# A change to a kernel

A Trainium2 kernel in Tile. Each change is traced through the code before it is run; then its result is given, and at the end why.

## The inputs

From the reference program:

~~~python
D_MODEL = 2048
BATCH = 1
SEQ = 256
DEPTH = 2
N_A_LAYERS = DEPTH // 2
N_B_LAYERS = DEPTH - N_A_LAYERS
CHUNK = 128
A_EXPAND = 2
A_WIDTH = A_EXPAND * D_MODEL
A_GROUPS = 8
A_GROUP_DIM = A_WIDTH // A_GROUPS
B_HEADS = 16
B_HEAD_DIM = D_MODEL // B_HEADS
B_WIDTH = B_HEADS * B_HEAD_DIM
Q_BLOCK = 128
DN_ALPHA = (2.0 * DEPTH) ** 0.25
DN_BETA = (8.0 * DEPTH) ** -0.25
LN_EPS = 1e-5
kernel_name = "yoco_gmlp_stickbreaking_deepnorm"
_drawn_inputs = setup_inputs
def setup_inputs(seed: int = 0) -> dict:
    key = jax.random.key(seed)
    ks = jax.random.split(key, 16)
    f32 = jnp.float32
    x = jax.random.normal(ks[0], (BATCH, SEQ, D_MODEL), f32)
    a_w_in = jax.random.normal(ks[1], (N_A_LAYERS, D_MODEL, 3 * A_WIDTH), f32) * D_MODEL ** -0.5
    a_b_in = 0.02 * jax.random.normal(ks[2], (N_A_LAYERS, 3 * A_WIDTH), f32)
    a_vln_g = 1.0 + 0.02 * jax.random.normal(ks[3], (N_A_LAYERS, A_WIDTH), f32)
    a_vln_b = 0.02 * jax.random.normal(ks[4], (N_A_LAYERS, A_WIDTH), f32)
    a_w_s = jax.random.normal(ks[5], (N_A_LAYERS, A_GROUPS, CHUNK, CHUNK), f32) * CHUNK ** -0.5
    a_b_s = 1.0 + 0.02 * jax.random.normal(ks[6], (N_A_LAYERS, A_GROUPS, CHUNK), f32)
    a_w_out = jax.random.normal(ks[7], (N_A_LAYERS, A_WIDTH, D_MODEL), f32) * (A_WIDTH ** -0.5 * DN_BETA)
    kv_w = jax.random.normal(ks[8], (D_MODEL, 2 * B_WIDTH), f32) * D_MODEL ** -0.5
    b_w_in = jax.random.normal(ks[9], (N_B_LAYERS, D_MODEL, 2 * B_WIDTH), f32) * D_MODEL ** -0.5
    b_w_out = jax.random.normal(ks[10], (N_B_LAYERS, B_WIDTH, D_MODEL), f32) * (B_WIDTH ** -0.5 * DN_BETA)
    ln_g = 1.0 + 0.02 * jax.random.normal(ks[11], (DEPTH, D_MODEL), f32)
    ln_b = 0.02 * jax.random.normal(ks[12], (DEPTH, D_MODEL), f32)
    return {"x": x, "a_w_in": a_w_in, "a_b_in": a_b_in, "a_vln_g": a_vln_g, "a_vln_b": a_vln_b,
            "a_w_s": a_w_s, "a_b_s": a_b_s, "a_w_out": a_w_out, "kv_w": kv_w,
            "b_w_in": b_w_in, "b_w_out": b_w_out, "ln_g": ln_g, "ln_b": ln_b}
def setup_inputs(seed=0):
    import zlib
    import numpy as np
    out = dict(_drawn_inputs(seed))
    spreads = {}
    factors = {'a_b_in': 8.0, 'a_vln_g': 8.0, 'a_vln_b': 8.0, 'a_b_s': 8.0}
    for name, (base, spread) in spreads.items():
        noise = np.random.default_rng([zlib.crc32(name.encode()), seed]).standard_normal(out[name].shape)
        drawn = base * np.exp(spread * noise) if base else spread * noise
        out[name] = __import__('jax').numpy.asarray(drawn.astype(out[name].dtype))
    for name, factor in factors.items():
        out[name] = (out[name] * factor).astype(out[name].dtype)
    return out
~~~

## The kernel

This version passes the check below.

~~~python
from contextlib import ExitStack
from itertools import zip_longest
import concourse.bass as bass
import concourse.tile as tile
from concourse import mybir
from concourse.masks import make_identity
from concourse._compat import with_exitstack
F32 = mybir.dt.float32
F32R = mybir.dt.float32r
AF = mybir.ActivationFunctionType
ALU = mybir.AluOpType
PSUM = bass.MemoryType.PSUM
P = 128
D = 2048
S = 256
NTOK = S // P
AW = 4096
G = 8
NT = 512
KD = D // P
KA = AW // P
HEADS = 16
HPT = NT // P
ALPHA = 4.0 ** 0.25
EPS = 1e-5
SCALE = float(P) ** -0.5
CK = 2
WB = 5
HPINS = {6: (0, 1)}
TAIL = 7
HEAD = 7
ACT_M = (1, 3)
PINS = {4: (0, 1), 5: (2, 3)}
WARM = 5
@with_exitstack
def trunk_kernel(ctx, tc, x, xT, w_in, b_in, vln_g, vln_b, w_sT, b_sT, w_out, kv_w, bw_in, bw_out, ln_g, ln_b, ln_gT, ln_bT, out):
    nc = tc.nc
    lead = ctx.enter_context(tc.tile_pool(name="lead", bufs=1))
    wraw = ctx.enter_context(tc.tile_pool(name="wraw", bufs=4))
    wspl = ctx.enter_context(tc.tile_pool(name="wspl", bufs=WB))
    big = ctx.enter_context(tc.tile_pool(name="big", bufs=26))
    bcp = ctx.enter_context(tc.tile_pool(name="bcp", bufs=3))
    const = ctx.enter_context(tc.tile_pool(name="const", bufs=1))
    small = ctx.enter_context(tc.tile_pool(name="small", bufs=4))
    ps_acc = ctx.enter_context(tc.tile_pool(name="ps_acc", bufs=4, space=PSUM))
    ps_aux = ctx.enter_context(tc.tile_pool(name="ps_aux", bufs=4, space=PSUM))
    uid = [0]
    def nm(s):
        uid[0] += 1
        return f"{s}_{uid[0]}"
    def big_tile(shape, dt, s):
        return big.tile(shape, dt, tag="big", name=nm(s))
    def aux(s):
        return ps_aux.tile([P, NT], F32, tag="aux", name=nm(s))
    last_w = []
    def bcast(row, q=nc.gpsimd, after=None):
        t = bcp.tile([P, NT], F32, tag="bc", name=nm("bc"))
        d = q.dma_start(t, row.partition_broadcast(P))
        if after:
            order(after, d)
        return t
    def split(hi, lo, src):
        h = nc.scalar.copy(hi, src)
        return h, nc.vector.tensor_tensor(out=lo, in0=src, in1=hi.bitcast(F32), op=ALU.subtract)
    def order(*ins):
        for a, b in zip(ins, ins[1:]):
            tc.add_manual_dep(b.ins, a.ins.name,
                              mybir.DependencyInfo(mybir.DependencyClass.NoSync, mybir.DependencyReason.DATA),
                              reason="issue order")
    def mm3(acc, ah, al, bh, bl, start, stop, **kw):
        first = nc.tensor.matmul(acc, lhsT=ah, rhs=bh, start=start, stop=False, **kw)
        nc.tensor.matmul(acc, lhsT=ah, rhs=bl, start=False, stop=False, **kw)
        nc.tensor.matmul(acc, lhsT=al, rhs=bh, start=False, stop=stop, **kw)
        return first
    lead.tile([P, P - P // 4], F32, name="pad")
    xTh = lead.tile([P, KD, S], F32R, name="xTh")
    xTl = lead.tile([P, KD, S], F32R, name="xTl")
    ident = lead.tile([P, P], F32, name="ident")
    ntri = lead.tile([P, P], F32R, name="ntri")
    nones = lead.tile([P, P], F32R, name="nones")
    tri_f = lead.tile([P, P], F32, name="tri_f")
    make_identity(nc, ident)
    zrow = big_tile([P, 512], F32, "zrow")
    nc.vector.memset(zrow, 0.0)
    eps_t = const.tile([P, 1], F32, name="eps_t")
    nc.vector.memset(eps_t, EPS)
    lut = small.tile([P, 1], F32, tag="lut", name="lut", bufs=1)
    nc.scalar.activation(lut, eps_t, AF.Gelu_apprx_tanh)
    wz = big_tile([P, 512], F32R, "wz")
    nc.vector.tensor_copy(wz, zrow)
    warm = aux("warm")
    for i in range(WARM):
        nc.tensor.matmul(warm[:, 0:512], lhsT=wz[:, 0:P], rhs=wz, start=(i == 0), stop=(i == WARM - 1))
    def load_chunk(wv, c, col0, spill=False, ahead=None):
        r = wraw.tile([P, CK, NT], F32, tag="raw", name=nm("raw"))
        src = wv[:, c * CK : (c + 1) * CK, col0 : col0 + NT]
        if not ahead:
            last_w[:] = [nc.sync.dma_start(r, src)]
        if spill:
            wh, wl = big_tile([P, CK, NT], F32R, "wh"), big_tile([P, CK, NT], F32R, "wl")
        else:
            wh = wspl.tile([P, CK, NT], F32R, tag="wh", name=nm("wh"))
            wl = wspl.tile([P, CK, NT], F32R, tag="wl", name=nm("wl"))
        if ahead:
            steps = []
            for j in range(CK):
                x_split = ahead(j - CK)
                nc.sync.dma_start(r[:, j, :], src[:, j, :])
                steps += [split(wh[:, j, :], wl[:, j, :], r[:, j, :]), x_split]
            for engine in zip(*steps):
                order(*engine)
        else:
            split(wh, wl, r)
        return wh, wl
    def gemm(w, col0, nk, stat, evac, tail=0, head=0, ahead=None, halves=False, cuts=1, after=None):
        w_ = NT // cuts
        accs = [ps_acc.tile([P, w_ if tok else NT], F32, tag="acc", name=nm("acc")) for tok in range(NTOK)]
        wv = w.rearrange("(k p) n -> p k n", p=P)
        nch = nk // CK
        wh, wl = [None] * nch, [None] * nch
        def load(c):
            halve = halves and c == 0
            if ahead and not halve:
                ahead(c)
            wh[c], wl[c] = load_chunk(wv, c, col0, spill=nch - tail <= c < nch - WB or c < head - WB, ahead=ahead if halve else None)
        full = [(slice(0, NT), accs[0])], [(slice(0, w_), accs[1])]
        for i in range(1, cuts):
            full[1].append((slice(i * w_, (i + 1) * w_), ps_aux.tile([P, w_], F32, tag="aux", name=nm("acc"))))
        def use(c, toks, pieces=full):
            first = None
            for j in range(CK):
                k = c * CK + j
                sh, sl = stat(k)
                for tok in toks:
                    ts = slice(tok * P, (tok + 1) * P)
                    for cs, acc in pieces[tok]:
                        m = mm3(acc, sh[:, ts], sl[:, ts], wh[c][:, j, cs], wl[c][:, j, cs],
                                start=(k == 0), stop=(k == nk - 1))
                        first = first or m
            return first
        both = list(range(NTOK))
        for c in range(head):
            if c < head - WB:
                load(c)
            else:
                with tc.issue_after(after[0][0] if c < 6 else after[1][0]):
                    load(c)
            first = use(c, [0])
            for m in HPINS.get(c, ()):
                order(after[1][1][m], first)
        for c in range(head):
            use(c, [1])
        for c in range(head, nch - tail):
            load(c)
            use(c, both)
        for c in range(nch - tail, nch):
            load(c)
            use(c, [0])
        if tail:
            pins = evac(0, accs[0]) or {}
            for cs, acc in full[1]:
                for c in range(nch - tail, nch):
                    first = use(c, [1], (None, [(cs, acc)]))
                    for t in pins.get(c - (nch - tail), ()):
                        order(t, first)
                evac(1, acc, cs)
        else:
            for tok in both:
                evac(tok, accs[tok])
    def rsqrt_var(mv, s, fill=None):
        ve = small.tile([P, 1], F32, tag="ve", name=nm("ve"))
        nc.vector.tensor_scalar(out=ve, in0=mv[:, 1:2], scalar1=EPS, scalar2=None, op0=ALU.add)
        sd = small.tile([P, 1], F32, tag="sd", name=nm("sd"))
        nc.scalar.activation(sd, ve, AF.Sqrt)
        y0 = small.tile([P, 1], F32, tag="y0", name=nm("y0"))
        fillers = fill() if fill else []
        chain = [nc.vector.reciprocal(y0, sd)]
        t = small.tile([P, 1], F32, tag="nt", name=nm("nt"))
        chain.append(nc.vector.tensor_scalar(out=t, in0=y0, scalar1=y0, scalar2=ve, op0=ALU.mult, op1=ALU.mult))
        t2 = small.tile([P, 1], F32, tag="nt2", name=nm("nt2"))
        chain.append(nc.vector.tensor_scalar(out=t2, in0=t, scalar1=-0.5, scalar2=1.5, op0=ALU.mult, op1=ALU.add))
        y1 = small.tile([P, 1], F32, tag="y1", name=nm(s))
        chain.append(nc.vector.tensor_tensor(out=y1, in0=y0, in1=t2, op=ALU.mult))
        order(*[i for pair in zip_longest(fillers, chain) for i in pair if i is not None])
        return y1, chain[-1]
    def aggregate(stats, s, fill=None):
        mv = small.tile([P, 2], F32, tag="mv", name=nm("mv"))
        nc.vector.bn_aggr(mv, stats)
        return mv, *rsqrt_var(mv, s, fill and (lambda: fill(mv)))
    def ln_apply(dst, src, mv, rstd, g, b):
        nc.vector.scalar_tensor_tensor(out=dst, in0=src, scalar=mv[:, 0:1], in1=g, op0=ALU.subtract, op1=ALU.mult)
        nc.vector.scalar_tensor_tensor(out=dst, in0=dst, scalar=rstd, in1=b, op0=ALU.mult, op1=ALU.add)
    xTv = xT.rearrange("(k p) t -> p k t", p=P)
    def load_xT(a, b, q):
        xr = big_tile([P, b - a, S], F32, "xTr")
        q.dma_start(xr, xTv[:, a:b, :])
        for i in range(a, b, 2):
            e = min(i + 2, b)
            done = split(xTh[:, i:e, :], xTl[:, i:e, :], xr[:, i - a : e - a, :])
        return done
    def xstat(k):
        return xTh[:, k, :], xTl[:, k, :]
    def x_ahead(c):
        if c < 0:
            return load_xT(c + CK, c + CK + 1, nc.scalar)
        else:
            load_xT(c * CK, (c + 1) * CK, nc.sync)
    vt = []
    vstats = const.tile([P, NTOK, G, 6], F32, name="vstats")
    for n in range(G):
        v = big_tile([P, NTOK, NT], F32, "v")
        vt.append(v)
        bias = []
        def ahead(c, n=n, bias=bias):
            if n == 0 and c < 0:
                return x_ahead(c)
            if n == 0:
                x_ahead(c)
            if c == 5:
                bias.append(bcast(b_in[AW + n * NT : AW + (n + 1) * NT], nc.sync, after=last_w[0]))
        def evac_v(tok, acc, v=v, bias=bias, n=n):
            nc.vector.tensor_tensor(out=v[:, tok, :], in0=acc, in1=bias[0], op=ALU.add)
            nc.scalar.activation(v[:, tok, :], v[:, tok, :], AF.Gelu_apprx_tanh)
            nc.vector.bn_stats(vstats[:, tok, n, :], v[:, tok, :])
        gemm(w_in, AW + n * NT, KD, xstat, evac_v, ahead=ahead, halves=n == 0)
    wsh = big_tile([P, G, P], F32R, "wsh")
    wsl = big_tile([P, G, P], F32R, "wsl")
    wsr = big_tile([P, G, P], F32, "wsr")
    nc.sync.dma_start(wsr, w_sT.rearrange("g s t -> s g t"))
    nc.gpsimd.affine_select(out=wsr, in_=wsr, pattern=[[0, G], [1, P]], base=0, channel_multiplier=-1,
                            compare_op=ALU.is_ge, fill=0.0)
    split(wsh, wsl, wsr)
    bs = const.tile([P, G], F32, name="bs")
    nc.sync.dma_start(bs, b_sT)
    vmv, vrs = [], []
    for tok in range(NTOK):
        m, r, _ = aggregate(vstats[:, tok, :, :], f"vrs{tok}")
        m2 = const.tile([P, 2], F32, name=f"vmv{tok}")
        r2 = const.tile([P, 1], F32, name=f"vrstd{tok}")
        nc.vector.tensor_copy(m2, m)
        nc.vector.tensor_copy(r2, r)
        vmv.append(m2)
        vrs.append(r2)
    zTh, zTl = [], []
    for n in range(G):
        gam = bcast(vln_g[n * NT : (n + 1) * NT])
        bet = bcast(vln_b[n * NT : (n + 1) * NT])
        v = vt[n]
        vh = big_tile([P, NTOK, NT], F32R, "vh")
        vl = big_tile([P, NTOK, NT], F32R, "vl")
        for tok in range(NTOK):
            ln_apply(v[:, tok, :], v[:, tok, :], vmv[tok], vrs[tok], gam, bet)
            split(vh[:, tok, :], vl[:, tok, :], v[:, tok, :])
        u = big_tile([P, NTOK, NT], F32, "u")
        ubias = bcast(b_in[n * NT : (n + 1) * NT])
        gt = big_tile([P, NTOK, NT], F32, "g")
        gbias = bcast(b_in[2 * AW + n * NT : 2 * AW + (n + 1) * NT])
        u_last = n % 2 == 1
        def gate(tok, gt=gt, u=u):
            nc.vector.tensor_tensor(out=gt[:, tok, :], in0=gt[:, tok, :], in1=u[:, tok, :], op=ALU.mult)
        def evac_u(tok, acc, u=u, bias=ubias, vh=vh, vl=vl, n=n, last=u_last):
            nc.vector.tensor_tensor(out=u[:, tok, :], in0=acc, in1=bias, op=ALU.add)
            nc.scalar.activation(u[:, tok, :], u[:, tok, :], AF.Gelu_apprx_tanh)
            mp = aux("mix")
            mm3(mp, wsh[:, n, :], wsl[:, n, :], vh[:, tok, :], vl[:, tok, :], True, True)
            nc.vector.scalar_tensor_tensor(out=u[:, tok, :], in0=mp, scalar=bs[:, n : n + 1], in1=u[:, tok, :],
                                           op0=ALU.add, op1=ALU.mult)
            if last:
                gate(tok)
        def evac_g(tok, acc, gt=gt, bias=gbias, last=not u_last):
            nc.vector.tensor_tensor(out=gt[:, tok, :], in0=acc, in1=bias, op=ALU.add)
            nc.scalar.activation(gt[:, tok, :], gt[:, tok, :], AF.Silu)
            if last:
                gate(tok)
        parts = [(n * NT, evac_u), (2 * AW + n * NT, evac_g)]
        for col0, evac in parts[::-1] if u_last else parts:
            gemm(w_in, col0, KD, xstat, evac)
        zh = big_tile([P, HPT, S], F32R, "zh")
        zl = big_tile([P, HPT, S], F32R, "zl")
        zTh.append(zh)
        zTl.append(zl)
        for half in range(2):
            tp = aux("ztp")
            for kk in range(2):
                for tok in range(NTOK):
                    c = (2 * half + kk) * P
                    nc.tensor.transpose(out=tp[:, (kk * NTOK + tok) * P : (kk * NTOK + tok + 1) * P],
                                        in_=gt[:, tok, c : c + P], identity=ident)
            hs = slice(2 * half, 2 * half + 2)
            split(zh[:, hs, :], zl[:, hs, :], tp.rearrange("p (k t) -> p k t", k=2))
    def residual_gemm(w, nk, stat, rt, layer, finish, fill=None, cuts=1):
        groups = 3 + cuts
        stats = [small.tile([P, groups, 6], F32, tag=f"st{tok}{cuts}", name=nm("st"), bufs=1) for tok in range(NTOK)]
        gb = []
        for n in range(4):
            last = n == 3
            def evac(tok, acc, cs=slice(0, NT), n=n, last=last):
                r = rt[n][:, tok, cs]
                with tc.high_priority():
                    nc.vector.scalar_tensor_tensor(out=r, in0=r, scalar=ALPHA, in1=acc, op0=ALU.mult, op1=ALU.add)
                    if last and cuts > 1 and tok == 0:
                        for i in range(cuts):
                            nc.vector.bn_stats(stats[tok][:, n + i, :], rt[n][:, tok, i * NT // cuts : (i + 1) * NT // cuts])
                    else:
                        nc.vector.bn_stats(stats[tok][:, n + cs.start * cuts // NT, :], r)
                    if last and cs.stop == NT:
                        mv, rstd, ins = aggregate(stats[tok], "lrs", fill and (lambda mv: fill(tok, mv, gb)))
                        return finish(tok, mv, rstd, gb, ins)
            if last:
                for m in range(4):
                    cs = slice(m * NT, (m + 1) * NT)
                    lt = big_tile([P, 2, NT], F32, "lgb")
                    g, b = lt[:, 0, :], lt[:, 1, :]
                    nc.gpsimd.dma_start(g, ln_g[layer, cs].partition_broadcast(P))
                    nc.gpsimd.dma_start(b, ln_b[layer, cs].partition_broadcast(P))
                    gb.append((g, b))
            gemm(w, n * NT, nk, stat, evac, tail=TAIL if last else 0, cuts=cuts if last else 1)
        return gb
    xv = x.rearrange("(c p) n -> p c n", p=P)
    rt = []
    for n in range(4):
        r = big_tile([P, NTOK, NT], F32, "r")
        nc.gpsimd.dma_start(r, xv[:, :, n * NT : (n + 1) * NT])
        rt.append(r)
    gT = const.tile([P, KD], F32, name="gT")
    bT = const.tile([P, KD], F32, name="bT")
    nc.gpsimd.dma_start(gT, ln_gT)
    nc.gpsimd.dma_start(bT, ln_bT)
    anchor = []
    def center(tok, mv, gb, m):
        r = rt[m][:, tok, :]
        return nc.vector.scalar_tensor_tensor(out=r, in0=r, scalar=mv[:, 0:1], in1=gb[m][0], op0=ALU.subtract, op1=ALU.mult)
    def fill1(tok, mv, gb):
        return [center(tok, mv, gb, m) for m in range(1)]
    def finish1(tok, mv, rstd, gb, ins):
        last = []
        anchor.append((ins.ins, last))
        for m in range(4):
            r = rt[m][:, tok, :]
            g, b = gb[m]
            with tc.issue_after(ins.ins):
                if m in ACT_M:
                    nc.vector.tensor_scalar(out=r, in0=r, scalar1=mv[:, 0:1], scalar2=rstd, op0=ALU.subtract, op1=ALU.mult)
                else:
                    if m >= 1:
                        center(tok, mv, gb, m)
                    nc.vector.scalar_tensor_tensor(out=r, in0=r, scalar=rstd, in1=b, op0=ALU.mult, op1=ALU.add)
            tp = aux("xtp")
            for kk in range(4):
                c = slice(kk * P, (kk + 1) * P)
                t = nc.tensor.transpose(out=tp[:, c], in_=r[:, c], identity=ident)
            last.append(t)
            if m in ACT_M:
                xf = bcp.tile([P, NT], F32, tag="bc", name=nm("xf"))
                for kk in range(4):
                    c, k = slice(kk * P, (kk + 1) * P), 4 * m + kk
                    nc.scalar.activation(xf[:, c], tp[:, c], AF.Identity, scale=gT[:, k : k + 1], bias=bT[:, k : k + 1])
                tp = xf
            ks, ts = slice(4 * m, 4 * m + 4), slice(tok * P, (tok + 1) * P)
            split(xTh[:, ks, ts], xTl[:, ks, ts], tp.rearrange("p (k t) -> p k t", k=4))
        return {c: [last[m] for m in ms] for c, ms in PINS.items()}
    def zstat(k):
        return zTh[k // HPT][:, k % HPT, :], zTl[k // HPT][:, k % HPT, :]
    gb0 = residual_gemm(w_out, KA, zstat, rt, 0, finish1, fill=fill1)
    nc.vector.memset(tri_f, -1.0)
    nc.vector.tensor_copy(nones, tri_f)
    nc.gpsimd.affine_select(out=tri_f, in_=tri_f, pattern=[[-1, P]], base=0, channel_multiplier=1,
                            compare_op=ALU.is_ge, fill=0.0)
    nc.vector.tensor_copy(ntri, tri_f)
    SC = S + P
    CUMSUM = {3: 0, 5: 1}
    def padded(s):
        t = big_tile([P, 2, NT], F32R, s)
        nc.vector.tensor_copy(t[:, :, 0:P], zero)
        return t
    zero = big_tile([P, 2, P], F32, "zero")
    nc.vector.memset(zero, 0.0)
    def scratch(s, w):
        return bcp.tile([P, 2, w], F32, tag="bc", name=nm(s))
    def diag(t):
        for h in range(2):
            d = t[:, h, 0:S].rearrange("p (c w) -> p c w", w=P)
            nc.gpsimd.affine_select(out=d, in_=d, pattern=[[0, 2], [1, P]], base=-1, channel_multiplier=-1,
                                    compare_op=ALU.is_ge, fill=0.0)
    sps, wts = [], []
    kw = dict(skip_group_check=True)
    def gemm_T(w, col0, evac, hook=None):
        accs = [ps_acc.tile([P, NT], F32, tag="acc", name=nm("acc")) for _ in range(2)]
        wv = w.rearrange("(k p) n -> p k n", p=P)
        for c in range(KD // CK):
            wh, wl = load_chunk(wv, c, col0)
            first = None
            for i in range(HPT):
                o = accs[i // 2][:, (i % 2) * S : (i % 2 + 1) * S]
                for j in range(CK):
                    k = c * CK + j
                    cs = slice(i * P, (i + 1) * P)
                    m = mm3(o, wh[:, j, cs], wl[:, j, cs], xTh[:, k, :], xTl[:, k, :],
                            start=(k == 0 and i % 2 == 0), stop=(k == KD - 1), **kw)
                    first = first or m
            if hook:
                hook(c, first)
        for i in range(2):
            evac(slice(2 * i, 2 * i + 2), accs[i].rearrange("p (h t) -> p h t", h=2))
    def scores(i, qT, kT):
        (qh, ql), (kh, kl) = qT, kT
        zps = []
        sp = scratch("sp", SC)
        for hh in range(2):
            h = 2 * i + hh
            zp = aux("zp")
            mm3(zp[:, 0:S], kh[:, h, P:S], kl[:, h, P:S], qh[:, h, :], ql[:, h, :], True, False, **kw)
            mm3(zp[:, S : 2 * S], kh[:, h, 0:P], kl[:, h, 0:P], qh[:, h, :], ql[:, h, :], False, False, **kw)
            nc.scalar.activation(sp[:, hh, :], zp[:, P:NT], AF.Abs)
            zps.append(zp)
        nc.scalar.activation(sp, sp, AF.Exp, scale=-1.0)
        nc.scalar.activation(sp, sp, AF.Ln, bias=1.0)
        for hh in range(2):
            nc.vector.scalar_tensor_tensor(out=sp[:, hh, :], in0=zps[hh][:, P:NT], scalar=0.0, in1=sp[:, hh, :],
                                           op0=ALU.max, op1=ALU.add)
        diag(sp)
        return zps, sp
    def weights(zps, sp, i, after):
        sph, spl = sps
        split(sph[:, :, P:NT], spl[:, :, P:NT], sp)
        w = scratch("w", SC)
        for hh, zp in enumerate(zps):
            for s_ in (sph, spl):
                m = nc.tensor.matmul(zp[:, P:NT], lhsT=ntri, rhs=s_[:, hh, P:NT], start=False, stop=False, **kw)
                order(after, m)
            for s_ in (sph, spl):
                m = nc.tensor.matmul(zp[:, S : 2 * S], lhsT=nones, rhs=s_[:, hh, 0:S], start=False, stop=s_ is spl, **kw)
                order(after, m)
            nc.scalar.activation(w[:, hh, :], zp[:, P:NT], AF.Exp)
        diag(w)
        split(wts[i][0][:, :, P:NT], wts[i][1][:, :, P:NT], w)
    def weighted(i, v, sg, z2h, z2l):
        vh, vl = v
        wh, wl = wts[i]
        op = aux("op")
        for hh in range(2):
            h = 2 * i + hh
            hs = slice(h * P, (h + 1) * P)
            o = op[:, hh * S : (hh + 1) * S]
            mm3(o, vh[:, 0, hs], vl[:, 0, hs], wh[:, hh, S:NT], wl[:, hh, S:NT], hh == 0, False, **kw)
            mm3(o, vh[:, 1, hs], vl[:, 1, hs], wh[:, hh, 0:S], wl[:, hh, 0:S], False, hh == 1, **kw)
        z2 = scratch("z2", S)
        i2 = slice(2 * i, 2 * i + 2)
        nc.vector.tensor_tensor(out=z2, in0=op.rearrange("p (h t) -> p h t", h=2), in1=sg[:, i2, :], op=ALU.mult)
        split(z2h[:, i2, :], z2l[:, i2, :], z2)
    z2s = []
    for j in range(4):
        v = big_tile([P, NTOK, NT], F32R, "avh"), big_tile([P, NTOK, NT], F32R, "avl")
        gemm(kv_w, D + j * NT, KD, xstat, lambda tok, acc, v=v: split(v[0][:, tok, :], v[1][:, tok, :], acc),
             head=HEAD if j == 0 else 0, after=anchor)
        if j == 0:
            sps += [padded("sph"), padded("spl")]
            wts += [(padded("wth"), padded("wtl")) for _ in range(HPT // 2)]
        kT = big_tile([P, HPT, S], F32R, "kTh"), big_tile([P, HPT, S], F32R, "kTl")
        gemm_T(kv_w, j * NT, lambda i, acc, kT=kT: split(kT[0][:, i, :], kT[1][:, i, :], acc))
        qT = big_tile([P, HPT, S], F32R, "qTh"), big_tile([P, HPT, S], F32R, "qTl")
        def evac_q(i, acc, qT=qT):
            h, l = qT[0][:, i, :], qT[1][:, i, :]
            nc.scalar.mul(h, acc, SCALE)
            nc.vector.scalar_tensor_tensor(out=l, in0=acc, scalar=SCALE, in1=h.bitcast(F32), op0=ALU.mult, op1=ALU.subtract)
        gemm_T(bw_in, j * NT, evac_q)
        if j == 0:
            for m in ACT_M:
                (g, b), r = gb0[m], rt[m]
                for t, op in ((g, ALU.mult), (b, ALU.add)):
                    nc.vector.tensor_tensor(out=r, in0=r, in1=t.unsqueeze(1).to_broadcast([P, NTOK, NT]), op=op)
        pre = nc.scalar.preload_act_table_set("natural_log_exp_and_others")
        tc.keep_in_program_order(pre)
        zz = [scores(i, qT, kT) for i in range(HPT // 2)]
        def hook(c, first, zz=zz):
            if c in CUMSUM:
                weights(*zz[CUMSUM[c]], CUMSUM[c], first)
        sg = big_tile([P, HPT, S], F32, "sg")
        gemm_T(bw_in, D + j * NT, lambda i, acc, sg=sg: nc.scalar.activation(sg[:, i, :], acc, AF.Silu), hook)
        z2h, z2l = big_tile([P, HPT, S], F32R, "z2h"), big_tile([P, HPT, S], F32R, "z2l")
        z2s.append((z2h, z2l))
        for i in range(HPT // 2):
            weighted(i, v, sg, z2h, z2l)
    def z2stat(k):
        h, l = z2s[k // HPT]
        return h[:, k % HPT, :], l[:, k % HPT, :]
    ov = out.rearrange("(c p) n -> p c n", p=P)
    def fill2(tok, mv, gb):
        return [center(tok, mv, gb, m) for m in range(3)]
    def finish2(tok, mv, rstd, gb, ins):
        steps = [ins]
        for m in range(4):
            r, b = rt[m][:, tok, :], gb[m][1]
            w_ = NT // 2 if m == 3 else NT
            for c in range(0, NT, w_):
                cs = slice(c, c + w_)
                steps.append(nc.vector.scalar_tensor_tensor(out=r[:, cs], in0=r[:, cs], scalar=rstd, in1=b[:, cs],
                                                            op0=ALU.mult, op1=ALU.add))
                nc.sync.dma_start(ov[:, tok, m * NT + c : m * NT + c + w_], r[:, cs])
            if m + 3 < 4:
                steps.append(center(tok, mv, gb, m + 3))
        order(*steps)
    residual_gemm(bw_out, KD, z2stat, rt, 1, finish2, fill=fill2, cuts=2)
_INS = ["x", "xT", "w_in", "b_in", "vln_g", "vln_b", "w_sT", "b_sT", "w_out", "kv_w", "bw_in", "bw_out", "ln_g", "ln_b", "ln_gT", "ln_bT"]
def kernel(x, a_w_in, a_b_in, a_vln_g, a_vln_b, a_w_s, a_b_s, a_w_out, kv_w, b_w_in, b_w_out, ln_g, ln_b):
    import numpy as np
    import concourse.bacc as bacc
    from concourse.bass_utils import run_bass_kernel_spmd
    c = np.ascontiguousarray
    x = np.asarray(x)
    arrays = {
        "x": c(x[0]),
        "xT": c(x[0].T),
        "w_in": c(a_w_in[0]),
        "b_in": c(a_b_in[0]),
        "vln_g": c(a_vln_g[0]),
        "vln_b": c(a_vln_b[0]),
        "w_sT": c(np.asarray(a_w_s)[0].transpose(0, 2, 1)),
        "b_sT": c(np.asarray(a_b_s)[0].T),
        "w_out": c(a_w_out[0]),
        "kv_w": c(kv_w),
        "bw_in": c(b_w_in[0]),
        "bw_out": c(b_w_out[0]),
        "ln_g": c(ln_g),
        "ln_b": c(ln_b),
        "ln_gT": c(np.asarray(ln_g)[0].reshape(KD, P).T),
        "ln_bT": c(np.asarray(ln_b)[0].reshape(KD, P).T),
    }
    nc = bacc.Bacc("TRN2", target_bir_lowering=False, num_devices=1)
    args = [nc.dram_tensor(f"in_{n}", arrays[n].shape, mybir.dt.from_np(arrays[n].dtype), kind="ExternalInput").ap()
            for n in _INS]
    args.append(nc.dram_tensor("out_0", (S, D), F32, kind="ExternalOutput").ap())
    with tile.TileContext(nc, schedule_with_timeline_sim=True) as tc:
        trunk_kernel(tc, *args)
    r = run_bass_kernel_spmd(nc, [{f"in_{n}": arrays[n] for n in _INS}], core_ids=[0])
    return r.results[0]["out_0"].reshape(1, S, D)
~~~

## The check

Each version is built for the chip and then run in the instruction-level simulator with its race detector on. The run must end, and the outputs must be finite and agree with the reference within bounds. A version can fail by a data race, a semaphore race, a deadlock, NaN or inf, wrong values, a read of memory that it has not written, or a refusal by the build. The simulator fills memory that was never written with NaN and refuses most reads of bytes that still belong to an earlier tile. Tile gives a tile its slot at its first write; tiles of one tag take their slots in the order in which the code first writes them, while other ready work may be reordered; a deadlock over slots is found when the kernel is built. The race detector takes semaphore waits and drains, with what follows from them, as order. Queue order serves between TensorE's matmuls and transposes, except in the row-tile case below; on another engine it does not order a compute instruction's write after an earlier compute instruction's read, whatever the distance. It also counts as data races, when nothing orders them, two engines on one PSUM bank and 32-partition quadrant, reads included; two matmuls from different row tiles of one tiling mode into one bank and quadrant; and two Pool instructions in which different Q7 cores both read or both write the same 16 partitions, the cores being counted from each operand's start partition. A wait on an engine's compute instruction covers its earlier compute instructions. Most reads of SBUF or PSUM bytes last written under another tensor's name are refused, padding included.

## Change 1, to the kernel above

~~~diff
--- before.py
+++ after.py
@@ -32,6 +32,12 @@
 ACT_M = (1, 3)
 PINS = {4: (0, 1), 5: (2, 3)}
 WARM = 5
+NP = 2
+def plan(nk, tail=0):
+    each = (nk - 2 * NP) // CK
+    one = ["P1", "Q5", "P2", 1, "P6", 1, "P7", 1, 1, "Q3"] + [1] * (each - 4)
+    zero = [0, "Q4"] + [0] * (each - tail - 1)
+    return one + zero
 @with_exitstack
 def trunk_kernel(ctx, tc, x, xT, w_in, b_in, vln_g, vln_b, w_sT, b_sT, w_out, kv_w, bw_in, bw_out, ln_g, ln_b, ln_gT, ln_bT, out):
     nc = tc.nc
@@ -42,8 +48,7 @@
     bcp = ctx.enter_context(tc.tile_pool(name="bcp", bufs=3))
     const = ctx.enter_context(tc.tile_pool(name="const", bufs=1))
     small = ctx.enter_context(tc.tile_pool(name="small", bufs=4))
-    ps_acc = ctx.enter_context(tc.tile_pool(name="ps_acc", bufs=4, space=PSUM))
-    ps_aux = ctx.enter_context(tc.tile_pool(name="ps_aux", bufs=4, space=PSUM))
+    ps = ctx.enter_context(tc.tile_pool(name="ps", bufs=8, space=PSUM))
     uid = [0]
     def nm(s):
         uid[0] += 1
@@ -51,7 +56,7 @@
     def big_tile(shape, dt, s):
         return big.tile(shape, dt, tag="big", name=nm(s))
     def aux(s):
-        return ps_aux.tile([P, NT], F32, tag="aux", name=nm(s))
+        return ps.tile([P, NT], F32, tag="ps", name=nm(s))
     last_w = []
     def bcast(row, q=nc.gpsimd, after=None):
         t = bcp.tile([P, NT], F32, tag="bc", name=nm("bc"))
@@ -114,7 +119,7 @@
         return wh, wl
     def gemm(w, col0, nk, stat, evac, tail=0, head=0, ahead=None, halves=False, cuts=1, after=None):
         w_ = NT // cuts
-        accs = [ps_acc.tile([P, w_ if tok else NT], F32, tag="acc", name=nm("acc")) for tok in range(NTOK)]
+        accs = [ps.tile([P, w_ if tok else NT], F32, tag="ps", name=nm("acc")) for tok in range(NTOK)]
         wv = w.rearrange("(k p) n -> p k n", p=P)
         nch = nk // CK
         wh, wl = [None] * nch, [None] * nch
@@ -125,7 +130,7 @@
             wh[c], wl[c] = load_chunk(wv, c, col0, spill=nch - tail <= c < nch - WB or c < head - WB, ahead=ahead if halve else None)
         full = [(slice(0, NT), accs[0])], [(slice(0, w_), accs[1])]
         for i in range(1, cuts):
-            full[1].append((slice(i * w_, (i + 1) * w_), ps_aux.tile([P, w_], F32, tag="aux", name=nm("acc"))))
+            full[1].append((slice(i * w_, (i + 1) * w_), ps.tile([P, w_], F32, tag="ps", name=nm("acc"))))
         def use(c, toks, pieces=full):
             first = None
             for j in range(CK):
@@ -167,6 +172,118 @@
         else:
             for tok in both:
                 evac(tok, accs[tok])
+    kw = dict(skip_group_check=True)
+    def a_forms(h, l, p):
+        raw = big_tile([P, 2 * p, S], F32, "ar")
+        nc.vector.tensor_tensor(out=raw, in0=h.bitcast(F32), in1=l.bitcast(F32), op=ALU.add)
+        a11, a21, a12, a22 = [raw[:, k * p : (k + 1) * p, t * P : (t + 1) * P] for k in range(2) for t in range(2)]
+        f = big_tile([P, 4, p, P], F32, "af")
+        fh, fl = big_tile([P, 4, p, P], F32R, "afh"), big_tile([P, 4, p, P], F32R, "afl")
+        for i, (a, b, op) in enumerate([(a21, a22, ALU.subtract), (f[:, 0], a11, ALU.subtract),
+                                        (a11, a21, ALU.subtract), (a12, f[:, 1], ALU.add)]):
+            nc.vector.tensor_tensor(out=f[:, i], in0=a, in1=b, op=op)
+        split(fh, fl, f)
+        return fh, fl
+    def block(w, cols, nk, stat, forms, p, plan, snap, final, tail=0):
+        wv = w.rearrange("(k p) n -> p k n", p=P)
+        b = [None] * 4
+        def bank(i):
+            if b[i] is None:
+                b[i] = ps.tile([P, NT], F32, tag="ps", name=nm("acc"))
+                return b[i], True
+            return b[i], False
+        def load(k, half):
+            r = big_tile([P, CK, NT], F32, "sraw")
+            nc.sync.dma_start(r[:, 0:p, :], wv[:, k : k + p, cols[half] : cols[half] + NT])
+            return r[:, 0:p, :]
+        def add(dst, src):
+            nc.vector.tensor_tensor(out=dst, in0=dst, in1=src, op=ALU.add)
+        raw = {}
+        def product(i, src, a):
+            wh = wspl.tile([P, CK, NT], F32R, tag="wh", name=nm("wh"))
+            wl = wspl.tile([P, CK, NT], F32R, tag="wl", name=nm("wl"))
+            split(wh[:, 0:p, :], wl[:, 0:p, :], src)
+            acc, new = bank(i)
+            for j in range(p):
+                ah, al = a(j)
+                mm3(acc, ah, al, wh[:, j, :], wl[:, j, :], new and j == 0, j == p - 1, **kw)
+            return acc
+        def quarter(k0, tok):
+            def a(j):
+                return tuple(t[:, tok * P : (tok + 1) * P] for t in stat(k0 + j))
+            return a
+        def form(i):
+            return lambda j: (forms[0][:, i, j, :], forms[1][:, i, j, :])
+        def P1():
+            raw["x"], raw["y"], raw["z"] = load(0, 0), load(0, 1), load(p, 1)
+            snap("P1", product(1, raw["x"], quarter(0, 0)))
+            add(raw["x"], raw["y"])
+        def Q5():
+            snap("Q5", product(2, raw["x"], form(0)))
+            add(raw["x"], raw["z"])
+            add(raw["y"], raw["z"])
+        def P2():
+            raw["w"] = load(p, 0)
+            product(0, raw["w"], quarter(p, 0))
+        def P6():
+            snap("P6", product(1, raw["x"], form(1)))
+            add(raw["x"], raw["w"])
+        def P7():
+            snap("P7", product(1, raw["y"], form(2)))
+        def Q3():
+            product(2, raw["z"], form(3))
+        def Q4():
+            product(1, raw["x"], quarter(p, 1))
+        steps = dict(P1=P1, Q5=Q5, P2=P2, P6=P6, P7=P7, Q3=Q3, Q4=Q4)
+        left = {h: [2 * p + c * CK for c in range((nk - 2 * p) // CK)] for h in (0, 1)}
+        def use(half, k0, wh, wl, toks):
+            first = None
+            for j in range(CK):
+                k = k0 + j
+                sh, sl = stat(k)
+                for tok in toks:
+                    ts = slice(tok * P, (tok + 1) * P)
+                    acc, new = bank(2 * half + tok)
+                    m = mm3(acc, sh[:, ts], sl[:, ts], wh[:, j, :], wl[:, j, :], new, k == nk - 1, **kw)
+                    first = first or m
+            return first
+        for s in plan:
+            if isinstance(s, str):
+                steps[s]()
+                continue
+            k = left[s].pop(0)
+            wh, wl = load_chunk(wv, k // CK, cols[s])
+            use(s, k, wh, wl, (1, 0) if s else (0, 1))
+            if not left[s]:
+                for tok in range(NTOK):
+                    final(tok, s, b[2 * s + tok])
+        if tail:
+            late = []
+            for i, k in enumerate(left[0]):
+                late.append((k, *load_chunk(wv, k // CK, cols[0], spill=i < len(left[0]) - WB)))
+                use(0, *late[-1], (0,))
+            pins = final(0, 0, b[0]) or {}
+            for i, chunk in enumerate(late):
+                first = use(0, *chunk, (1,))
+                for t in pins.get(i, ()):
+                    order(t, first)
+            final(1, 0, b[1])
+        assert len(left[0]) == tail and not left[1]
+    def bias_block(w, cols, nk, stat, forms, p, plan, bias, dst, then):
+        def snap(name, acc):
+            tok, half = dict(P1=(0, 0), Q5=(1, 1), P6=(0, 1), P7=(1, 1))[name]
+            d = dst(tok, half)
+            if name == "P7":
+                nc.vector.tensor_tensor(out=d, in0=d, in1=acc, op=ALU.subtract)
+            elif name == "P6":
+                nc.vector.tensor_tensor(out=d, in0=bias[half], in1=acc, op=ALU.subtract)
+            else:
+                nc.vector.tensor_tensor(out=d, in0=acc, in1=bias[half], op=ALU.add)
+        def final(tok, half, acc):
+            d = dst(tok, half)
+            nc.vector.tensor_tensor(out=d, in0=acc, in1=bias[half] if (tok, half) == (1, 0) else d, op=ALU.add)
+            then(tok, half)
+        block(w, cols, nk, stat, forms, p, plan, snap, final)
     def rsqrt_var(mv, s, fill=None):
         ve = small.tile([P, 1], F32, tag="ve", name=nm("ve"))
         nc.vector.tensor_scalar(out=ve, in0=mv[:, 1:2], scalar1=EPS, scalar2=None, op0=ALU.add)
@@ -205,9 +322,14 @@
             return load_xT(c + CK, c + CK + 1, nc.scalar)
         else:
             load_xT(c * CK, (c + 1) * CK, nc.sync)
+    def pair_bias(*cols):
+        t = big_tile([P, 2, NT], F32, "pb")
+        for i, c in enumerate(cols):
+            nc.gpsimd.dma_start(t[:, i, :], b_in[c : c + NT].partition_broadcast(P))
+        return [t[:, i, :] for i in range(2)]
     vt = []
     vstats = const.tile([P, NTOK, G, 6], F32, name="vstats")
-    for n in range(G):
+    for n in range(2):
         v = big_tile([P, NTOK, NT], F32, "v")
         vt.append(v)
         bias = []
@@ -223,6 +345,17 @@
             nc.scalar.activation(v[:, tok, :], v[:, tok, :], AF.Gelu_apprx_tanh)
             nc.vector.bn_stats(vstats[:, tok, n, :], v[:, tok, :])
         gemm(w_in, AW + n * NT, KD, xstat, evac_v, ahead=ahead, halves=n == 0)
+    xforms = a_forms(xTh[:, 0 : 2 * NP, :], xTl[:, 0 : 2 * NP, :], NP)
+    for n in range(2, G, 2):
+        pair = [big_tile([P, NTOK, NT], F32, "v") for _ in range(2)]
+        vt += pair
+        bias = pair_bias(AW + (n + 1) * NT, AW + n * NT)
+        def v_then(tok, half, pair=pair, n=n):
+            d = pair[1 - half][:, tok, :]
+            nc.scalar.activation(d, d, AF.Gelu_apprx_tanh)
+            nc.vector.bn_stats(vstats[:, tok, n + 1 - half, :], d)
+        bias_block(w_in, (AW + (n + 1) * NT, AW + n * NT), KD, xstat, xforms, NP, plan(KD), bias,
+                   lambda tok, half, pair=pair: pair[1 - half][:, tok, :], v_then)
     wsh = big_tile([P, G, P], F32R, "wsh")
     wsl = big_tile([P, G, P], F32R, "wsl")
     wsr = big_tile([P, G, P], F32, "wsr")
@@ -252,29 +385,20 @@
             ln_apply(v[:, tok, :], v[:, tok, :], vmv[tok], vrs[tok], gam, bet)
             split(vh[:, tok, :], vl[:, tok, :], v[:, tok, :])
         u = big_tile([P, NTOK, NT], F32, "u")
-        ubias = bcast(b_in[n * NT : (n + 1) * NT])
         gt = big_tile([P, NTOK, NT], F32, "g")
-        gbias = bcast(b_in[2 * AW + n * NT : 2 * AW + (n + 1) * NT])
-        u_last = n % 2 == 1
-        def gate(tok, gt=gt, u=u):
-            nc.vector.tensor_tensor(out=gt[:, tok, :], in0=gt[:, tok, :], in1=u[:, tok, :], op=ALU.mult)
-        def evac_u(tok, acc, u=u, bias=ubias, vh=vh, vl=vl, n=n, last=u_last):
-            nc.vector.tensor_tensor(out=u[:, tok, :], in0=acc, in1=bias, op=ALU.add)
-            nc.scalar.activation(u[:, tok, :], u[:, tok, :], AF.Gelu_apprx_tanh)
-            mp = aux("mix")
-            mm3(mp, wsh[:, n, :], wsl[:, n, :], vh[:, tok, :], vl[:, tok, :], True, True)
-            nc.vector.scalar_tensor_tensor(out=u[:, tok, :], in0=mp, scalar=bs[:, n : n + 1], in1=u[:, tok, :],
-                                           op0=ALU.add, op1=ALU.mult)
-            if last:
-                gate(tok)
-        def evac_g(tok, acc, gt=gt, bias=gbias, last=not u_last):
-            nc.vector.tensor_tensor(out=gt[:, tok, :], in0=acc, in1=bias, op=ALU.add)
-            nc.scalar.activation(gt[:, tok, :], gt[:, tok, :], AF.Silu)
-            if last:
-                gate(tok)
-        parts = [(n * NT, evac_u), (2 * AW + n * NT, evac_g)]
-        for col0, evac in parts[::-1] if u_last else parts:
-            gemm(w_in, col0, KD, xstat, evac)
+        cols = (2 * AW + n * NT, n * NT)
+        def ug_then(tok, half, gt=gt, u=u, vh=vh, vl=vl, n=n):
+            if half:
+                nc.scalar.activation(u[:, tok, :], u[:, tok, :], AF.Gelu_apprx_tanh)
+                mp = aux("mix")
+                mm3(mp, wsh[:, n, :], wsl[:, n, :], vh[:, tok, :], vl[:, tok, :], True, True)
+                nc.vector.scalar_tensor_tensor(out=u[:, tok, :], in0=mp, scalar=bs[:, n : n + 1], in1=u[:, tok, :],
+                                               op0=ALU.add, op1=ALU.mult)
+            else:
+                nc.scalar.activation(gt[:, tok, :], gt[:, tok, :], AF.Silu)
+                nc.vector.tensor_tensor(out=gt[:, tok, :], in0=gt[:, tok, :], in1=u[:, tok, :], op=ALU.mult)
+        bias_block(w_in, cols, KD, xstat, xforms, NP, plan(KD), pair_bias(*cols),
+                   lambda tok, half, gt=gt, u=u: (gt, u)[half][:, tok, :], ug_then)
         zh = big_tile([P, HPT, S], F32R, "zh")
         zl = big_tile([P, HPT, S], F32R, "zl")
         zTh.append(zh)
@@ -288,16 +412,28 @@
                                         in_=gt[:, tok, c : c + P], identity=ident)
             hs = slice(2 * half, 2 * half + 2)
             split(zh[:, hs, :], zl[:, hs, :], tp.rearrange("p (k t) -> p k t", k=2))
-    def residual_gemm(w, nk, stat, rt, layer, finish, fill=None, cuts=1):
+    def residual_gemm(w, nk, stat, forms, rt, layer, finish, fill=None, cuts=1):
         groups = 3 + cuts
         stats = [small.tile([P, groups, 6], F32, tag=f"st{tok}{cuts}", name=nm("st"), bufs=1) for tok in range(NTOK)]
-        gb = []
+        gb, evacs = [], []
+        def snap(name, acc, n):
+            tok, half = dict(P1=(0, 0), Q5=(1, 1), P6=(0, 1), P7=(1, 1))[name]
+            r = rt[n + 1 - half][:, tok, :]
+            if name == "P7":
+                nc.vector.tensor_tensor(out=r, in0=r, in1=acc, op=ALU.subtract)
+            else:
+                nc.vector.scalar_tensor_tensor(out=r, in0=r, scalar=ALPHA, in1=acc, op0=ALU.mult,
+                                               op1=ALU.subtract if name == "P6" else ALU.add)
         for n in range(4):
             last = n == 3
-            def evac(tok, acc, cs=slice(0, NT), n=n, last=last):
+            paired = n < 2 or cuts == 1
+            def evac(tok, acc, cs=slice(0, NT), n=n, last=last, paired=paired):
                 r = rt[n][:, tok, cs]
                 with tc.high_priority():
-                    nc.vector.scalar_tensor_tensor(out=r, in0=r, scalar=ALPHA, in1=acc, op0=ALU.mult, op1=ALU.add)
+                    if paired and (tok, n % 2) != (1, 1):
+                        nc.vector.tensor_tensor(out=r, in0=r, in1=acc, op=ALU.add)
+                    else:
+                        nc.vector.scalar_tensor_tensor(out=r, in0=r, scalar=ALPHA, in1=acc, op0=ALU.mult, op1=ALU.add)
                     if last and cuts > 1 and tok == 0:
                         for i in range(cuts):
                             nc.vector.bn_stats(stats[tok][:, n + i, :], rt[n][:, tok, i * NT // cuts : (i + 1) * NT // cuts])
@@ -314,7 +450,15 @@
                     nc.gpsimd.dma_start(g, ln_g[layer, cs].partition_broadcast(P))
                     nc.gpsimd.dma_start(b, ln_b[layer, cs].partition_broadcast(P))
                     gb.append((g, b))
-            gemm(w, n * NT, nk, stat, evac, tail=TAIL if last else 0, cuts=cuts if last else 1)
+            if not paired:
+                gemm(w, n * NT, nk, stat, evac, tail=TAIL if last else 0, cuts=cuts if last else 1)
+            elif n % 2:
+                ends = evacs.pop(), evac
+                block(w, (n * NT, (n - 1) * NT), nk, stat, forms, NP, plan(nk, TAIL if last else 0),
+                      lambda name, acc, n=n: snap(name, acc, n - 1),
+                      lambda tok, half, acc, ends=ends: ends[1 - half](tok, acc), tail=TAIL if last else 0)
+            else:
+                evacs.append(evac)
         return gb
     xv = x.rearrange("(c p) n -> p c n", p=P)
     rt = []
@@ -361,7 +505,8 @@
         return {c: [last[m] for m in ms] for c, ms in PINS.items()}
     def zstat(k):
         return zTh[k // HPT][:, k % HPT, :], zTl[k // HPT][:, k % HPT, :]
-    gb0 = residual_gemm(w_out, KA, zstat, rt, 0, finish1, fill=fill1)
+    zforms = a_forms(zTh[0], zTl[0], NP)
+    gb0 = residual_gemm(w_out, KA, zstat, zforms, rt, 0, finish1, fill=fill1)
     nc.vector.memset(tri_f, -1.0)
     nc.vector.tensor_copy(nones, tri_f)
     nc.gpsimd.affine_select(out=tri_f, in_=tri_f, pattern=[[-1, P]], base=0, channel_multiplier=1,
@@ -383,9 +528,8 @@
             nc.gpsimd.affine_select(out=d, in_=d, pattern=[[0, 2], [1, P]], base=-1, channel_multiplier=-1,
                                     compare_op=ALU.is_ge, fill=0.0)
     sps, wts = [], []
-    kw = dict(skip_group_check=True)
     def gemm_T(w, col0, evac, hook=None):
-        accs = [ps_acc.tile([P, NT], F32, tag="acc", name=nm("acc")) for _ in range(2)]
+        accs = [ps.tile([P, NT], F32, tag="ps", name=nm("acc")) for _ in range(2)]
         wv = w.rearrange("(k p) n -> p k n", p=P)
         for c in range(KD // CK):
             wh, wl = load_chunk(wv, c, col0)
@@ -481,6 +625,8 @@
         z2s.append((z2h, z2l))
         for i in range(HPT // 2):
             weighted(i, v, sg, z2h, z2l)
+        if j == 0:
+            z2forms = a_forms(z2h, z2l, NP)
     def z2stat(k):
         h, l = z2s[k // HPT]
         return h[:, k % HPT, :], l[:, k % HPT, :]
@@ -500,7 +646,7 @@
             if m + 3 < 4:
                 steps.append(center(tok, mv, gb, m + 3))
         order(*steps)
-    residual_gemm(bw_out, KD, z2stat, rt, 1, finish2, fill=fill2, cuts=2)
+    residual_gemm(bw_out, KD, z2stat, z2forms, rt, 1, finish2, fill=fill2, cuts=2)
 _INS = ["x", "xT", "w_in", "b_in", "vln_g", "vln_b", "w_sT", "b_sT", "w_out", "kv_w", "bw_in", "bw_out", "ln_g", "ln_b", "ln_gT", "ln_bT"]
 def kernel(x, a_w_in, a_b_in, a_vln_g, a_vln_b, a_w_s, a_b_s, a_w_out, kv_w, b_w_in, b_w_out, ln_g, ln_b):
     import numpy as np
~~~

### Trace

1. Hunks in order.
 - `NP = 2` and `plan(nk, tail)` are new: a list of named steps and half indices.
 - Pools `ps_acc`, `ps_aux` (4 + 4 banks, tags acc/aux) become `ps`, 8 banks, tag "ps". `aux`, `gemm`, and `gemm_T` move there.
 - `a_forms`: four "big" tiles ("ar", "af", "afh", "afl"). `block`: four "sraw" tiles in "big", four banks, wspl tags wh/wl. `bias_block` adds snapshots and finals.
 - `pair_bias`: one "big" tile instead of two "bc" tiles.
 - v phase: n = 0, 1 by `gemm`, then three pairs by `block`. Gate phase: g and u of each n as one `block`.
 - `residual_gemm`: layer 0 both pairs by `block`, layer 1 the first pair only.
 - `zforms`, `z2forms` are new; `kw` moves up.

2. Plan counts. nk = 16: each = 6; ones = 4 + 2 = 6, zeros = 1 + 5 = 6. nk = 32, tail 0: 14 and 14. nk = 32, tail 7: zeros 1 + 6 = 7, seven left, which meets `assert len(left[0]) == tail`. `left` starts at k = 4, even, so `k // CK` picks the right pair of rows.

3. Is the algebra right? Unpacking gives a11, a21, a12, a22 (token, k part). Forms: f0 = a21-a22, f1 = f0-a11, f2 = a11-a21, f3 = a12+f1. With B11 = x, B12 = y, B22 = z, B21 = w:
 - Bank 0: A11's snapshot P1 plus P2 gives A11B11 + A12B21.
 - (0,1): -(P1+P6) + Q5 + Q3. The f0 terms cancel, leaving A11B12 + A12B22.
 - (1,1): Q5 - (P1+P6+P7) = A21B12 + A22B22.
 - (1,0): P1+P6+P7+Q4 = A21B11 + A22B21.
 All four blocks match. Bias is added once each: P1, Q5 add it, P6 has `in0=bias[half]`, and (1,0) gets it in `final`. In the residual, ALPHA is applied by the snapshot for three blocks and by `(tok, n % 2) != (1, 1)`'s else branch for tok 1, half 0 (n odd).

4. Do the flags hold? `start` is true only at a bank's first matmul (`new and j == 0`, or `new` returned once by `bank`). Each accumulator owns a whole bank, so no other group's first matmul clears its written bits; later products add. No half-0 chunk enters bank 1 before P7's snapshot, since zeros follow all ones. Bank 2's Q5 snapshot precedes its first chunk in program order, and Tile orders that read against the next matmul. Each snapshot has one PSUM input, legal on VectorE.

5. Bank pool: a `block` takes 4 of 8 and mix or ztp tiles need 1 each. No excess there. Sizes: every new big tile is at most 1024 fp32 per partition, 4096 bytes, the slot size already used, so SBUF size is not raised.

6. Do 26 "big" slots suffice in the gate phase? Take n = 6 just before w: wsh, wsl, afh, afl (4); zh/zl of n = 0..5 (12); v[7] (1); vh, vl (2); pb (1); x, y, z (3); gt, first written by P1's snapshot (1); u, by Q5's snapshot (1). Sum 25; `raw["w"] = load(p, 0)` makes 26. It fits exactly.

7. Now n = 7. wsh, wsl, afh, afl 4; zh/zl of n = 0..6, 14; v[7] is freed after its splits; vh, vl 2; pb 1; x, y, z 3; gt, u 2. Sum 26. w is the 27th.
 What could free a slot without w?
 - y dies in P7 and z in Q3, but P7's `product` takes a wspl "wh" tile, and P2's "wh" is first written earlier in that tag's order, from w. P6 and P7 are behind it.
 - vh, vl, wsh, wsl are read by the mix, whose "ps" tile comes after bank 0's, first written by P2 from w.
 - pb, gt, u wait on finals; afh/afl on P6, P7, Q3; the z tiles on `residual_gemm`.
 None is free. w waits for a slot whose release waits on w.

8. Is it only that narrow place? Check `residual_gemm` at layer 0, n = 3. `if last:` writes four "lgb" tiles before `block`. Live: zh/zl 16, rt 4 (all read and written by the residual, and later by layer 1), zforms afh/afl 2, lgb 4 = 26. `P1` then loads x, y, z: 27, 28, 29. The z tiles are all read by this very block, beginning with `quarter(0, 0)` in P1, which needs x. lgb is released by later layer norm work, which needs the finals. No release exists here either. Before the change the same point held 16 + 4 + 4 = 24, and the four spill tiles came after zh/zl of groups 0 to 3 had been used for the last time.

9. Could the first pair of layer 0 also stick? 16 + 4 + 2 + 4 sraw = 26: it fits. Making zforms takes 16 + 4 + 4 = 24. In the v phase far fewer are live: 8 v, 2 forms, pb, 4 sraw.

10. Remaining places. `late` in the tail: 7 chunks, the first two spill, five use the wspl slots; pins 4 and 5 index inside 7. Layer 1's `paired` is false for n = 2, 3, so its `cuts` path is the old one. Nothing new reads unwritten bytes: `load` returns only `r[:, 0:p, :]`, with p = 2 covering the tile.

11. Weighing. Arithmetic, flags and operands hold. The tag "big" needs 27 slots in the gate block at n = 7 and 29 at layer 0's second pair, against 26. Both follow from the order of first writes, hence on every schedule, and a cycle over slots is found at build, ahead of any run. The forecast is a deadlock, met first at w's load with n = 7.

Verdict before the run: it deadlocks (chance of passing: 4 in 100).

### Result

The version deadlocked.

~~~text
DeadlockException: Deadlock detected!
Tile raw_809_4177 (needed by I-4178, InstDMACopy from kernel.py::103) is waiting for a slot of tag 'raw' of pool 'wraw' (bufs=4); all of that tag's slots are held by raw_790_4071, raw_796_4102, raw_801_4131, raw_804_4149.
Tile sraw_786_4058 (needed by I-4059, InstDMACopy from kernel.py::197) is waiting for a slot of tag 'big' of pool 'big' (bufs=26); all of that tag's slots are held by afh_71_457, afl_72_458, g_775_4021, pb_776_4022, sraw_777_4025, sraw_778_4027, sraw_779_4029, u_774_4020, vh_772_4010, vl_773_4011, wsh_256_1434, wsl_257_1435, zh_340_1824, zh_411_2185, zh_482_2546, zh_553_2907, zh_624_3268, zh_695_3629, zh_766_3990, zl_341_1825, zl_412_2186, zl_483_2547, zl_554_2908, zl_625_3269, zl_696_3630, zl_767_3991.
If the tiles on a line above must be live at the same time, raise bufs= for their tag or give some of them another tag.
  line 679, in kernel: with tile.TileContext(nc, schedule_with_timeline_sim=True) as tc:
~~~

## Trying a fix

Steps 7 and 8 found it. `sraw_786` is their 27th tile, `w`, facing the 26 holders, `pb_776` included; `raw_809` queues behind it. Biases return to `bcast`'s "bc" slots; layer 0's `lgb` loads, step 8's excess, move past the products, since space for more big slots is lacking.

~~~diff
--- before.py
+++ after.py
@@ -324,8 +324,5 @@
             load_xT(c * CK, (c + 1) * CK, nc.sync)
     def pair_bias(*cols):
-        t = big_tile([P, 2, NT], F32, "pb")
-        for i, c in enumerate(cols):
-            nc.gpsimd.dma_start(t[:, i, :], b_in[c : c + NT].partition_broadcast(P))
-        return [t[:, i, :] for i in range(2)]
+        return [bcast(b_in[c : c + NT]) for c in cols]
     vt = []
     vstats = const.tile([P, NTOK, G, 6], F32, name="vstats")
@@ -429,4 +426,6 @@
             paired = n < 2 or cuts == 1
             def evac(tok, acc, cs=slice(0, NT), n=n, last=last, paired=paired):
+                if paired and n == 2 and tok == 0:
+                    norms()
                 r = rt[n][:, tok, cs]
                 with tc.high_priority():
@@ -443,5 +442,5 @@
                         mv, rstd, ins = aggregate(stats[tok], "lrs", fill and (lambda mv: fill(tok, mv, gb)))
                         return finish(tok, mv, rstd, gb, ins)
-            if last:
+            def norms():
                 for m in range(4):
                     cs = slice(m * NT, (m + 1) * NT)
@@ -451,4 +450,6 @@
                     nc.gpsimd.dma_start(b, ln_b[layer, cs].partition_broadcast(P))
                     gb.append((g, b))
+            if last and not paired:
+                norms()
             if not paired:
                 gemm(w, n * NT, nk, stat, evac, tail=TAIL if last else 0, cuts=cuts if last else 1)
~~~

Gate n = 7 then needs 26 big slots with `w`. Layer 0's second pair needs 16 + 4 + 2 + 4 = 26; when `norms` runs, forms, y, z and w are done, so 16 + 4 + 1 + 4 = 25. Two biases fit three "bc" slots, since `gam` and `bet` end in `ln_apply`. Both peaks are exact fits; rounding in the seven-product scheme is also untested. A pass is likely. Chance of passing: 83 in 100.

The patched version passed the check.

The run confirms that the patched version builds and passes the simulator; it was not run on a chip. It cures the fault; neither of its two moves was tested alone. Of steps 7 and 8, only step 7 names the reported wait: step 8's 27th tile is `x`, at layer 0's second pair. "past the products" is loose by one: `Q4` and half 0's chunks still follow `norms`. Given up is the biases' own slot: they again share three "bc" slots with `gam` and `bet`, as before change 1. Layer 0's `lgb` loads come later in the code. No big slot is spare at the two peaks, nor at layer 0's first pair, which step 9 counts at 26.

## Why change 1 failed

A tag's tiles get slots in the code order of their first writes, as the check's text says. A set that must be live together therefore has to fit, counting every tile whose release lies behind the waiting one. Before the change the gate phase kept weights in `wraw` and biases in "bc": at n = 7 `wsh`, `wsl`, 14 `zh`/`zl`, `vh`, `vl`, `u` and `g` made 20 of 26.

On a chip. The build stops while the instructions are being ordered, so no program exists and nothing reaches a chip.

The trace in hindsight. Step 7 decided it, down to the waiting tile. Step 11 is false in "29 at layer 0's second pair": `P2` loads w while x, y and z still live, so 26 + 4 = 30. Step 8's second fault stands in the code, but the build stopped earlier, so no run showed it by itself. The patched version removes it by loading `lgb` at the first half-1 final. Its pass settles the algebra, flags and banks of steps 3 to 5, as far as the check sees them.

To carry over. When a change adds tiles to a tag shared with long-lived results, count the live tiles at every place where they could peak, the last loop trip included. For each one, check whether its release depends on the waiting tile, through data or through the slot order of any tag.
